# Conv-output scratch layout, staging tiles for the output-projection operands, pool lifetimes, and start-up slot order

A Trainium2 kernel in Tile, reviewed for correctness before it was run.

## The reference

~~~python
import jax, jax.numpy as jnp
from jax import lax
import numpy as np
D_MODEL = 1024
BATCH = 1
SEQ = 2048
DEPTH = 1
D_MIX = 2 * D_MODEL
D_MLSTM = D_MIX // 2
N_MLSTM_HEADS = 4
DV_HEAD = D_MLSTM // N_MLSTM_HEADS
DQK_HEAD = DV_HEAD // 2
D_QK = N_MLSTM_HEADS * DQK_HEAD
D_CONV = D_MIX - D_MLSTM
N_CONV_GROUPS = 16
CONV_WIDTH = 3
CHUNK = 64
EPS = 1e-6
SPLIT_SIZES = (D_QK, D_QK, D_MLSTM, D_MLSTM, D_MLSTM, N_MLSTM_HEADS, N_MLSTM_HEADS,
               D_CONV, D_CONV, D_CONV, D_CONV)
IN_COLS = 2 * D_QK + 3 * D_MLSTM + 2 * N_MLSTM_HEADS + 4 * D_CONV
kernel_name = "hymba_mlstm_shortconv_hybrid"
def _split_points():
    pts = []
    acc = 0
    for s in SPLIT_SIZES[:-1]:
        acc += s
        pts.append(acc)
    return tuple(pts)
def rms_norm(x, g):
    xf = x.astype(jnp.float32)
    y = xf * lax.rsqrt(jnp.mean(xf * xf, axis=-1, keepdims=True) + EPS)
    return (y * g.astype(jnp.float32)).astype(x.dtype)
def group_rms_norm(x, g, n_groups, out_dtype):
    shp = x.shape
    xf = x.astype(jnp.float32).reshape(shp[:-1] + (n_groups, shp[-1] // n_groups))
    xf = xf * lax.rsqrt(jnp.mean(xf * xf, axis=-1, keepdims=True) + EPS)
    return (xf.reshape(shp) * g.astype(jnp.float32)).astype(out_dtype)
def mlstm_chunkwise(q, k, v, log_i, log_f):
    B_, H_, S_, dk = q.shape
    dv = v.shape[-1]
    nc = S_ // CHUNK
    def to_chunks(t):
        t = t.reshape((B_, H_, nc, CHUNK) + t.shape[3:])
        return jnp.moveaxis(t, 2, 0)
    qc = to_chunks(q.astype(jnp.float32))
    kc = to_chunks(k.astype(jnp.float32))
    vc = to_chunks(v.astype(jnp.float32))
    lic = to_chunks(log_i)
    bc = lax.cumsum(to_chunks(log_f), axis=3)
    causal = jnp.tril(jnp.ones((CHUNK, CHUNK), dtype=bool))
    def step(carry, xs):
        C, n, m = carry
        qx, kx, vx, li, b = xs
        D = b[..., :, None] - b[..., None, :] + li[..., None, :]
        D = jnp.where(causal, D, -jnp.inf)
        inter = b + m[..., None]
        m_comb = jnp.maximum(inter, jnp.max(D, axis=-1))
        Dw = jnp.exp(D - m_comb[..., None])
        inter_w = jnp.exp(inter - m_comb)
        s = jnp.einsum('bhtd,bhsd->bhts', qx, kx) * Dw
        num = (jnp.einsum('bhts,bhsv->bhtv', s, vx)
               + inter_w[..., None] * jnp.einsum('bhtd,bhdv->bhtv', qx, C))
        den = jnp.sum(s, axis=-1) + inter_w * jnp.einsum('bhtd,bhd->bht', qx, n)
        h = num / jnp.maximum(jnp.abs(den), jnp.exp(-m_comb))[..., None]
        bL = b[..., -1]
        a = bL[..., None] - b + li
        m_new = jnp.maximum(bL + m, jnp.max(a, axis=-1))
        decay = jnp.exp(bL + m - m_new)
        w = jnp.exp(a - m_new[..., None])
        kw = kx * w[..., None]
        C_new = decay[..., None, None] * C + jnp.einsum('bhsd,bhsv->bhdv', kw, vx)
        n_new = decay[..., None] * n + jnp.sum(kw, axis=2)
        return (C_new, n_new, m_new), h
    init = (jnp.zeros((B_, H_, dk, dv), jnp.float32),
            jnp.zeros((B_, H_, dk), jnp.float32),
            jnp.zeros((B_, H_), jnp.float32))
    _, hs = lax.scan(step, init, (qc, kc, vc, lic, bc))
    return jnp.moveaxis(hs, 0, 2).reshape(B_, H_, S_, dv)
def causal_depthwise_conv(u, w):
    S_ = u.shape[1]
    up = jnp.pad(u, ((0, 0), (CONV_WIDTH - 1, 0), (0, 0)))
    y = w[0] * up[:, 0:S_]
    for j in range(1, CONV_WIDTH):
        y = y + w[j] * up[:, j:j + S_]
    return y
def hybrid_layer(x, g_pre, g_post, w_in, b_i, b_f, g_head, conv_w, g_conv, w_out):
    B_, S_, _ = x.shape
    h = rms_norm(x, g_pre)
    proj = jnp.einsum('bsd,de->bse', h, w_in)
    q, k, v, o, z_m, i_pre, f_pre, u, gate_b, gate_c, z_c = jnp.split(
        proj, _split_points(), axis=-1)
    def heads(t, dh):
        return t.reshape(B_, S_, N_MLSTM_HEADS, dh).transpose(0, 2, 1, 3)
    qh = heads(q, DQK_HEAD) * (DQK_HEAD ** -0.5)
    kh = heads(k, DQK_HEAD)
    vh = heads(v, DV_HEAD)
    log_i = (i_pre.astype(jnp.float32) + b_i.astype(jnp.float32)).transpose(0, 2, 1)
    log_f = jax.nn.log_sigmoid(
        f_pre.astype(jnp.float32) + b_f.astype(jnp.float32)).transpose(0, 2, 1)
    hm = mlstm_chunkwise(qh, kh, vh, log_i, log_f)
    hm = hm.transpose(0, 2, 1, 3).reshape(B_, S_, D_MLSTM)
    hm = group_rms_norm(hm, g_head, N_MLSTM_HEADS, x.dtype)
    y_m = jax.nn.silu(z_m) * jax.nn.sigmoid(o) * hm
    conv = causal_depthwise_conv(gate_c * u, conv_w)
    y_c = jax.nn.silu(z_c) * group_rms_norm(gate_b * conv, g_conv, N_CONV_GROUPS, x.dtype)
    mix = jnp.concatenate([y_m, y_c], axis=-1)
    out = jnp.einsum('bse,ed->bsd', mix, w_out)
    return x + rms_norm(out, g_post)
def setup_inputs(seed: int = 0) -> dict:
    key = jax.random.key(seed)
    ks = jax.random.split(key, 11)
    x = jax.random.normal(ks[0], (BATCH, SEQ, D_MODEL), jnp.float32)
    norm_pre = 1.0 + 0.02 * jax.random.normal(ks[1], (DEPTH, D_MODEL), jnp.float32)
    norm_post = 1.0 + 0.02 * jax.random.normal(ks[2], (DEPTH, D_MODEL), jnp.float32)
    w_in = jax.random.normal(ks[3], (DEPTH, D_MODEL, IN_COLS), jnp.float32) * (D_MODEL ** -0.5)
    b_igate = 0.1 * jax.random.normal(ks[4], (DEPTH, N_MLSTM_HEADS), jnp.float32)
    b_fgate = (jnp.linspace(3.0, 6.0, N_MLSTM_HEADS, dtype=jnp.float32)[None, :]
               + 0.1 * jax.random.normal(ks[5], (DEPTH, N_MLSTM_HEADS), jnp.float32))
    head_norm = 1.0 + 0.02 * jax.random.normal(ks[6], (DEPTH, D_MLSTM), jnp.float32)
    conv_w = jax.random.normal(ks[7], (DEPTH, CONV_WIDTH, D_CONV), jnp.float32) * (CONV_WIDTH ** -0.5)
    conv_norm = 1.0 + 0.02 * jax.random.normal(ks[8], (DEPTH, D_CONV), jnp.float32)
    w_out = jax.random.normal(ks[9], (DEPTH, D_MIX, D_MODEL), jnp.float32) * (D_MIX ** -0.5)
    return {"x": x, "norm_pre": norm_pre, "norm_post": norm_post, "w_in": w_in,
            "b_igate": b_igate, "b_fgate": b_fgate, "head_norm": head_norm,
            "conv_w": conv_w, "conv_norm": conv_norm, "w_out": w_out}
def reference(x, norm_pre, norm_post, w_in, b_igate, b_fgate, head_norm, conv_w, conv_norm, w_out):
    for l in range(DEPTH):
        x = hybrid_layer(x, norm_pre[l], norm_post[l], w_in[l], b_igate[l], b_fgate[l],
                         head_norm[l], conv_w[l], conv_norm[l], w_out[l])
    return x
_drawn_inputs = setup_inputs
def setup_inputs(seed=0):
    import zlib
    import numpy as np
    out = dict(_drawn_inputs(seed))
    spreads = {}
    factors = {'norm_post': 11.309, 'b_igate': 64.0, 'head_norm': 34.611, 'conv_norm': 21.082}
    for name, (base, spread) in spreads.items():
        noise = np.random.default_rng([zlib.crc32(name.encode()), seed]).standard_normal(out[name].shape)
        drawn = base * np.exp(spread * noise) if base else spread * noise
        out[name] = __import__('jax').numpy.asarray(drawn.astype(out[name].dtype))
    for name, factor in factors.items():
        out[name] = (out[name] * factor).astype(out[name].dtype)
    return out
~~~

## The kernel before

This version passed the check below.

Parts that the change does not touch are left out, as marked.

~~~python
from collections import defaultdict
from contextlib import ExitStack
import concourse.bass as bass
import concourse.tile as tile
from concourse import mybir
from concourse.masks import make_identity
from concourse._compat import with_exitstack
F32 = mybir.dt.float32
F32R = mybir.dt.float32r
AF = mybir.ActivationFunctionType
ALU = mybir.AluOpType
PSUM = bass.MemoryType.PSUM
DRAM = bass.MemoryType.DRAM
P = 128
SEQ = 2048
DM = 1024
KT = DM // P
KH = KT // 2
NH = 4
DV = 256
HT = 1024
Q = 512
NC = HT // P
EPS = 1e-6
NEG = -1.0e30
VW = DV + 2
NPAIR = 32
NT = SEQ // P
NOUT = NT // 2
NG = NC // 2
SCALE = float(P) ** -0.5
NPROD = 7
NSTART = 2 * NPROD
PAIRS = (
    [(kind, h) for h in range(NH) for kind in ("qk", "v")]
    + [(kind, j) for g in range(NH) for kind, j in (("uc", 2 * g), ("uc", 2 * g + 1), ("bb", g), ("zz", g))]
    + [("oz", e) for e in range(2 * NH)]
)
def pair_columns(kind, i):
    return {
        "qk": (i * P, 512 + i * P),
        "v": (1024 + i * DV, 1024 + i * DV + P),
        "oz": (2048 + i * P, 3072 + i * P),
        "uc": (4104 + i * P, 6152 + i * P),
        "bb": (5128 + 2 * i * P, 5128 + (2 * i + 1) * P),
        "zz": (7176 + 2 * i * P, 7176 + (2 * i + 1) * P),
    }[kind]
@with_exitstack
def hybrid_layer_kernel(
    ctx: ExitStack,
    tc: tile.TileContext,
    x: bass.AP,
# ... lines 53 to 56 left out
    g_pre_t: bass.AP,
    g_post: bass.AP,
    gate_bias: bass.AP,
    g_head: bass.AP,
# ... lines 61 to 63 left out
):
    nc = tc.nc
    ENGINES = (nc.tensor.engine, nc.vector.engine, nc.scalar.engine, nc.gpsimd.engine, nc.sync.engine)
    traced = {}
    def in_order(start=False):
        ins = nc.cur_bb.bb.instructions
        n = traced.pop("n", 0)
        for i in ins[n:]:
            if i.engine not in ENGINES:
                continue
            prev = traced.get(i.engine)
            if prev is not None and not start:
                tc.add_manual_dep(
                    i, prev,
                    mybir.DependencyInfo(mybir.DependencyClass.NoSync, mybir.DependencyReason.DATA),
                    reason="in_order")
            traced[i.engine] = i.name
        traced["n"] = len(ins)
    const = ctx.enter_context(tc.tile_pool(name="const", bufs=1))
    dram = ctx.enter_context(tc.tile_pool(name="dram", bufs=1, space=DRAM))
    def scratch(name, shape):
        return [dram.tile(shape, F32, name=f"{name}{i}") for i in range(2)]
    y_scr = scratch("y_scr", [8, P, HT])
    h_scr = scratch("h_scr", [NH, NC, 2, P, P])
    g_scr = dram.tile([8, P, HT], F32, name="g_scr")
    graw_scr = scratch("graw_scr", [4, NH, HT])
    r_scr = dram.tile([HT], F32, name="r_scr")
    gate_scr = scratch("gate_scr", [2, NH, HT])
    qk_scr = [scratch("q_scr", [NH, P, HT]), scratch("k_scr", [NH, P, HT])]
    kt_scr = scratch("kt_scr", [NH, HT, P])
    v_scr = scratch("v_scr", [NH, HT, DV])
    row_scr = scratch("row_scr", [2, NH, HT])
    rstd_scr = dram.tile([NC, P], F32, name="rstd_scr")
    hop_scr = dram.tile([NPROD, P, KH, Q], F32, name="hop_scr")
    w_scr = dram.tile([NPAIR, 4, P, Q], F32, name="w_scr")
    o_scr = scratch("o_scr", [8, P, HT])
    wo_scr = [dram.tile([NPROD, P, KH, Q], F32, name=f"wo_scr{i}") for i in range(2)]
    c_scr = dram.tile([NT, P, DM], F32, name="c_scr")
    eps = const.tile([P, 1], F32, name="eps")
    nc.vector.memset(eps, EPS)
    tiny = const.tile([P, 1], F32, name="tiny")
    nc.scalar.activation(tiny, eps, AF.Sqrt)
    ident = const.tile([P, P], F32, name="ident")
    make_identity(nc, ident)
    cmask = const.tile([P, P], F32, name="cmask")
    nc.gpsimd.memset(cmask, 0.0)
    nc.gpsimd.affine_select(
        out=cmask, in_=cmask, compare_op=ALU.is_ge, fill=NEG, base=0,
        pattern=[[1, P]], channel_multiplier=-1,
    )
    zero = const.tile([P, P], F32, name="zero")
    nc.vector.memset(zero, 0.0)
    ones = const.tile([P, P], F32, name="ones")
    nc.vector.memset(ones, 1.0)
    mhalf = const.tile([P, 16], F32, name="mhalf")
    nc.vector.memset(mhalf, -0.5)
    gh = const.tile([P, KT], F32, name="gh")
    gc = const.tile([P, KT], F32, name="gc")
    gp = const.tile([P, KT], F32, name="gp")
    cw = const.tile([P, KT, 3], F32, name="cw")
    gb = const.tile([P, 2], F32, name="gb")
    halo = const.tile([P, KT, 2], F32, name="halo")
    nc.vector.memset(halo, 0.0)
    mcar = const.tile([NH, 1], F32, name="mcar")
    nc.vector.memset(mcar, 0.0)
    state = [const.tile([P, VW], F32, name=f"state{h}") for h in range(NH)]
    vH = const.tile([P, 2, VW], F32R, name="vH")
    vL = const.tile([P, 2, VW], F32R, name="vL")
# ... lines 132 to 135 left out
    rs = const.tile([P, NC], F32, name="rs")
    rs0 = const.tile([P, NC], F32, name="rs0")
    GW = 100
    wgt = const.tile([P, KT, GW], F32R, name="wgt")
    nc.vector.tensor_copy(wgt.rearrange("p k f -> p (k f)"), zero[:, 0:1].broadcast_to([P, KT * GW]))
    cpool = ctx.enter_context(tc.tile_pool(name="cpool", bufs=1, side="right"))
    wp = ctx.enter_context(tc.tile_pool(name="wp", bufs=5, side="right"))
    tpool = ctx.enter_context(tc.tile_pool(name="tpool", bufs=10))
    hpool = ctx.enter_context(tc.tile_pool(name="hpool", bufs=1, side="right"))
    sm = ctx.enter_context(tc.tile_pool(name="sm", bufs=2))
    rawp = ctx.enter_context(tc.tile_pool(name="rawp", bufs=9))
    pps = ctx.enter_context(tc.tile_pool(name="pps", bufs=4, space=PSUM))
    ps = ctx.enter_context(tc.tile_pool(name="ps", bufs=1, space=PSUM))
    def t5(name, dtype=F32):
        return tpool.tile([P, Q], dtype, tag="t5", name=name)
    def c4(tag, name, shape=None, dtype=F32):
        return cpool.tile(shape or [P, HT], dtype, tag=tag, name=name, bufs=2 if tag == "cv" else 1)
    def hop_tile(j, part, name, dtype=F32R):
        return hpool.tile([P, KH, Q], dtype, tag=f"h{j}{part}", name=name)
# ... lines 155 to 163 left out
    EVAC, WEIGHT, STORE, OTHER = range(4)
    agenda = defaultdict(list)
    clock = [0]
    seq = [0]
    def on(slot, fn, level=OTHER):
        seq[0] += 1
        agenda[max(slot, clock[0])].append((level, seq[0], fn))
    def later(d, fn, level=OTHER):
        on(clock[0] + d, fn, level)
    def store(dst, src, d=1):
        later(d, lambda: nc.sync.dma_start(dst, src), STORE)
    def run_slot():
        while agenda[clock[0]]:
            agenda[clock[0]].sort(key=lambda e: e[:2])
            agenda[clock[0]].pop(0)[2]()
        clock[0] += 1
        in_order()
    hops = {}
    wops = {}
    wraw = {}
    wsrc = {}
    TWO = [(0, 2 + c, j) for c, j in (
        (0, 0), (1, 0), (0, 3), (1, 3), (0, 1), (0, 2), (1, 1), (0, 4), (1, 2), (0, 5), (1, 4), (0, 6), (1, 5), (1, 6))]
    wseq = TWO + [(hf, n, j) for hf in range(2) for n in range(NPAIR) if hf or n > 3 for j in range(NPROD)]
    wseq += [(hf, n, j) for hf in (2, 3) for n in range(NOUT) for j in range(NPROD)]
    RAW = (0, None, None, 1, None, 3, None)
    SUM = (None, 2, 1, None, 0, None, 3)
    def y_quarter(pas, t, half):
        src = (y_scr, o_scr)[pas][t // NC]
        return src[4 * half : 4 * half + 4, :, t % NC * P : (t % NC + 1) * P].rearrange("e p t -> p e t")
    def load_raw(key, src):
        t = rawp.tile([P, Q], F32, tag="raw", name="wraw")
        nc.sync.dma_start(t if len(src.shape) == 2 else t.rearrange("p (e t) -> p e t", t=P), src)
        wraw[key] = t
    def kept(hf, n):
        return hf == 1 and n > 1
    def sub(out_, a, b):
        nc.vector.tensor_tensor(out_, a, b, ALU.subtract)
    def w_load(i):
        hf, n, j = wseq[i]
        if kept(hf, n):
            load_raw((hf, n, j), wt[n, RAW[j]] if SUM[j] is None else w_scr[n, SUM[j]])
            return
        for q in ((0,), (2,), (3,), (1,), (), (), ())[j]:
            load_raw((hf, n, q), wt[n, q] if hf < 2 else y_quarter(hf - 2, 2 * n + q // 2, q % 2))
    def w_sum(i):
        hf, n, j = key = wseq[i]
# ... lines 211 to 213 left out
        A = {q: wraw.get((hf, n, q)) for q in range(4)}
# ... lines 215 to 217 left out
        if j == 1:
            t = rawp.tile([P, Q], F32, tag="raw", name="s3")
            sub(t, A[0], A[2])
        elif j == 2:
            nc.vector.tensor_tensor(A[2], A[2], A[3], ALU.add)
            sub(A[0], A[2], A[0])
            t = A[0]
        elif j == 4:
            t = A[2]
        else:
            t = A[1]
            sub(t, A[1], A[0])
# ... lines 230 to 232 left out
        if hf == 0:
            store(w_scr[n, SUM[j]], t)
    def w_high(i):
        W = wp.tile([P, 2, KH, P], F32R, tag="w", name="w")
# ... lines 237 to 241 left out
    def plan_weights():
        for i in range(len(wseq)):
            s = NSTART + i
            for d, fn in ((8, w_load), (3, w_low), (4, w_high), (5, w_sum)):
                on(s - d, lambda i=i, fn=fn: fn(i), WEIGHT)
# ... lines 247 to 254 left out
    S = {}
    def seg(qd):
        return slice(Q * qd, Q * qd + Q)
    def in_sbuf(src, psum):
# ... lines 259 to 325 left out
    def conv_0(j, cu):
        cv = c4("cv", "cv")
        S["cv", j % 2] = cv
        nc.scalar.activation(cv, cu[:, 0:HT], AF.Copy, scale=cw[:, j, 0:1])
        nc.vector.tensor_copy(halo[:, j, :], cu[:, HT : HT + 2])
        for tap in (1, 2):
            later(tap, lambda tap=tap: nc.vector.scalar_tensor_tensor(
                cv, cu[:, tap : HT + tap], cw[:, j, tap : tap + 1], cv, ALU.mult, ALU.add))
    def take_bb(hf, g, ch, qd, src, psum):
        cv = S["cv", ch]
        if (ch, qd) == (0, 0):
            S["red"] = sm.tile([P, HT // 32], F32, tag="red", name="red", bufs=1)
        def mult():
            nc.vector.tensor_tensor(cv[:, seg(qd)], src, cv[:, seg(qd)], ALU.mult)
            later(1, square)
        def square():
            sq = t5("sq")
            nc.scalar.activation(sq, cv[:, seg(qd)], AF.Square)
            other = S.pop(("sq", qd), None)
            if other is None:
                S["sq", qd] = sq
            else:
                later(1, lambda: group_stat(g, qd, sq, other))
        if psum:
            mult()
        else:
            later(1, mult)
    def group_stat(g, qd, sq, other):
        red = S["red"][:, 16 * qd : 16 * qd + 16]
# ... lines 355 to 358 left out
        rstd(red, 1.0 / 64.0)
        later(3, lambda: group_norm(g, qd, red))
    def rstd(t, scale):
        nc.gpsimd.tensor_scalar(t, t, scale, EPS, ALU.mult, ALU.add)
        nc.gpsimd.tensor_tensor(t, t, mhalf[:, 0 : t.shape[-1]], ALU.pow)
    def group_norm(g, qd, red):
        bc = t5("bc")
        nc.vector.transpose(bc, red[:, :, None].broadcast_to([P, Q // 32, 32]))
        for ch in range(2):
            cv = S["cv", ch][:, seg(qd)]
            j = 2 * g + ch
            nc.vector.scalar_tensor_tensor(cv, cv, gc[:, j : j + 1], bc, ALU.mult, ALU.mult)
    def take_zz(hf, g, ch, qd, src, psum):
        def silu():
            sg = sigmoid(src)
            later(1, lambda: gate_zz(hf, g, ch, qd, src, sg))
        if psum:
            silu()
        else:
            later(1, silu)
    def gate_zz(hf, g, ch, qd, src, sg):
        cv = S["cv", ch][:, seg(qd)]
        nc.vector.tensor_tensor(sg, src, sg, ALU.mult)
        nc.vector.tensor_tensor(sg, sg, cv, ALU.mult)
        store(y_scr[hf][2 * g + ch][:, seg(qd)], sg)
    TAKE = {"qk": take_qk, "v": take_v, "oz": take_oz, "uc": take_uc, "bb": take_bb, "zz": take_zz}
    def part_store(n, ch, qd, src, psum):
        store(c_scr[2 * n + ch][:, seg(qd)], in_sbuf(src, psum))
    def part_load(n, ch, qd):
        S["pc", ch, qd] = t5("pc")
        nc.sync.dma_start(S["pc", ch, qd], c_scr[2 * n + ch][:, seg(qd)])
    def row_take(n, ch, qd, src, psum):
        t = 2 * n + ch
        end = n == NOUT - 1
        o = S["ot", t, qd] = op.tile([P, Q], F32, tag="ot", name="ot", bufs=4)
        nc.vector.tensor_tensor(o, src, S.pop(("pc", ch, qd)), ALU.add)
        full = ("oss", t) in S
        if not full:
            S["oss", t] = op.tile([P, 2], F32, tag="oss", name="oss", bufs=4)
        ss = S["oss", t][:, qd : qd + 1]
        if full != end:
            S["xr", t] = op.tile([P, DM], F32, tag="xr", name="xr")
            nc.sync.dma_start(S["xr", t], x[t * P : (t + 1) * P, :])
        def square():
            nc.scalar.activation(t5("junk"), o, AF.Square, accum_out=ss)
        def scale():
            nc.vector.tensor_tensor(o, o, S["gpost"][:, seg(qd)], ALU.mult)
        if not end:
            later(1, square)
            later(2, scale)
            if full:
                later(1, lambda: row_rstd(t))
                later(3, lambda: row_out(t))
            return
        square()
# ... lines 414 to 419 left out
    def row_rstd(t):
        a, b = (S["oss", t][:, qd : qd + 1] for qd in range(2))
        nc.gpsimd.tensor_tensor(a, a, b, ALU.add)
        rstd(a, 1.0 / DM)
    def row_out(t):
        xr, r = S.pop(("xr", t)), S.pop(("oss", t))[:, 0:1]
        for qd in (1, 0):
            o, dst = S.pop(("ot", t, qd)), out[t * P : (t + 1) * P, seg(qd)]
            nc.vector.scalar_tensor_tensor(o, o, r, xr[:, seg(qd)], ALU.mult, ALU.add)
            store(dst, o, 0 if t >= NT - 2 else 1)
    TAKE_OUT = (part_store, row_take)
    def bank_(name):
        return pps.tile([P, Q], F32, tag="pp", name=name)
    def products(hf, n, d_bank):
        bank = {}
        sb = {}
        def take(ch, qd, src, psum=False):
            if hf > 1:
                TAKE_OUT[hf - 2](n, ch, qd, src, psum)
# ... lines 439 to 441 left out
        def evac(j):
# ... lines 443 to 461 left out
            else:
                take(0, 1, bank["Y"], True)
        def step(j):
            if j < 2:
                bank["XD"[j]] = (bank_, d_bank)[j]("u" + "XD"[j])
# ... lines 467 to 469 left out
        return step
    def pair(hf, n):
        step = products(hf, n, bank_)
        for j in range(NPROD):
            step(j)
    def two_pairs():
        steps = {n: products(0, n, lambda name: ps.tile([P, Q], F32, tag="n", name=name, bufs=2)) for n in (2, 3)}
# ... lines 477 to 485 left out
    def gate_proj(terms):
        bank = ps.tile([P, Q], F32, tag="n", name="gate", bufs=2)[:GW]
# ... lines 488 to 497 left out
    def plan_gates(hf, s, scaled):
        W32 = HT * NH // P
        wide = lambda a: a.rearrange("h (c q) -> (h c) q", q=W32)
        f, li, e, d, s2, pz = (
            sm.tile([P, W32], F32, tag="g" + n, name="g" + n, bufs=1) for n in ("f", "li", "e", "d", "s2", "p"))
        R = {}
        def load():
            R["raw"] = sm.tile([P, 4, W32], F32, tag="graw", name="graww", bufs=1)
            for i in range(4):
                nc.sync.dma_start(R["raw"][:, i], wide(graw_scr[hf][i]))
            if scaled:
                R["r"] = sm.tile([P, W32], F32, tag="gr", name="gr", bufs=1)
# ... lines 510 to 576 left out
        def cols():
            pt = ps.tile([P, 2, NC, NH], F32, tag="g", name="gcol")
# ... lines 579 to 582 left out
        def cols_take():
            col = sm.tile([P, 2, NC, NH], F32, tag="col", name="col", bufs=2)
# ... lines 585 to 597 left out
    def plan_group(hf, h, g, s):
        st = {}
        ts = slice(2 * P * g, 2 * P * g + 2 * P)
        C = state[h]
        def load():
            st["qk"] = ml.tile([P, 2, 2, P], F32, tag="qk", name="qk")
            for i in range(2):
                nc.sync.dma_start(flat(st["qk"][:, i]), qk_scr[i][hf][h][:, ts])
            st["kT"] = ml.tile([P, 2, P], F32, tag="kT", name="kT")
            nc.sync.dma_start(st["kT"], kt_scr[hf][h][ts].rearrange("(c p) d -> p c d", p=P))
            st["v"] = ml.tile([P, 2, DV], F32, tag="v", name="vraw")
            nc.sync.dma_start(st["v"], v_scr[hf][h][ts].rearrange("(c p) d -> p c d", p=P))
            for i, key in enumerate(("R", "iw")):
                st[key] = ml.tile([P, 2, P], F32, tag=key, name=key, bufs=1 + i)
# ... lines 612 to 618 left out
        def weights_1():
            split_l(vH[:, :, :DV], vL[:, :, :DV], st["v"])
            nc.scalar.activation(st["R"], st["R"], AF.Exp)
            st["ss"] = sm.tile([P, 2], F32, tag="hss", name="hss")
        def scores():
            q, k = st["qk"][:, 0], st["qk"][:, 1]
            pt = st["sT"] = ps.tile([P, 2, P], F32, tag="s", name="sT")
# ... lines 626 to 635 left out
        def high(key):
            H = ml.tile([P, 2, P], F32R, tag=key + "H", name=key + "H")
            L = ml.tile([P, 2, P], F32R, tag=key + "L", name=key + "L")
# ... lines 639 to 649 left out
        def state_high():
            cH = ml.tile([P, VW], F32R, tag="cH", name="cH")
            cL = ml.tile([P, VW], F32R, tag="cL", name="cL")
# ... lines 653 to 656 left out
        def chunk(c):
            vc = (vH[:, c, :], vL[:, c, :])
            of = lambda key: tuple(t[:, c, :] for t in st[key])
            pn = st["n", c] = ps.tile([P, VW], F32, tag="n", name="num", bufs=2)
# ... lines 661 to 663 left out
            if not last(c):
                pu = st["u", c] = ps.tile([P, VW], F32, tag="n", name="upd", bufs=2)
# ... lines 666 to 670 left out
        def update(c):
# ... lines 672 to 676 left out
            rd = st["rd", c] = sm.tile([P, 1], F32, tag="rd", name="rd")
# ... lines 678 to 681 left out
        def readout(c):
            if not last(c):
                state_high()
            nb = st["num", c] = ml.tile([P, DV], F32, tag="num", name="numsb", bufs=2)
# ... lines 686 to 691 left out
        def out_():
            hT = ml.tile([P, 2, 8, 32], F32, tag="hT", name="hT")
# ... lines 694 to 714 left out
    def norm_fin():
        rstd(rs, 1.0 / DM)
        def turn():
            pt = ps.tile([NC, P], F32, tag="g", name="rsT")
            nc.tensor.transpose(pt, rs, ident)
            def go():
                rr = sm.tile([NC, P], F32, tag="rsrow", name="rsrow", bufs=1)
                nc.vector.tensor_copy(rr, pt)
                store(rstd_scr, rr)
            later(1, go)
        later(2, turn)
    def norm_bc():
        S["rb"] = c4("rb", "rstdbc")
        nc.sync.dma_start(S["rb"], rstd_scr.rearrange("c t -> (c t)")[None].broadcast_to([P, HT]))
    def hop_load(k):
        S["b", k] = []
        for half in range(2):
            t = c4("cv", "hb")
            nc.sync.dma_start(t, xt[half * KH + k, :, HT:])
            S["b", k].append(t)
    def hop_make(k):
        b1, b2 = S.pop(("b", k))
        B0, B1, B2, B3 = b1[:, seg(0)], b1[:, seg(1)], b2[:, seg(0)], b2[:, seg(1)]
        T = {}
        def put(j, t):
            store(hop_scr[j][:, k, :], t)
        def norm(half, t):
            kk = half * KH + k
            nc.vector.scalar_tensor_tensor(t, t, gp[:, kk : kk + 1], S["rb"], ALU.mult, ALU.mult)
        def first():
# ... lines 745 to 750 left out
        def third():
            tt = c4("cu", "hT12", [P, 2, Q])
            T[1], T[2] = tt[:, 0], tt[:, 1]
            sub(T[1], B1, B0)
# ... lines 755 to 761 left out
            put(1, T[3])
            put(5, T[4])
        for d, fn in enumerate((first, second, third, fourth)):
            later(d, fn)
    STAGE = ("cv", "cv", "cu", "rb")
    def hop_source(pas, j):
        if pas == 1:
            return hop_scr[j]
        half, ch = {0: (0, 0), 3: (1, 0), 6: (1, 1)}.get(j, (None, None))
        if half is None:
            return wo_scr[pas - 2][j]
        r = WOUT0[pas - 2] + half * KH * P
        return wout[r : r + KH * P, seg(ch)].rearrange("(e p) c -> p e c", p=P)
    def hop_fill(pas, m):
        j, half = divmod(m, 2)
        t = c4(STAGE[m % 4], "hst", [P, 2, Q])
        ks = slice(2 * half, 2 * half + 2)
        nc.sync.dma_start(t, hop_source(pas, j)[:, ks, :])
        return j, ks, t
    def hop_high(pas, m):
        j, ks, t = S["fill", pas, m]
        if m % 2 == 0:
            hops[pas, j] = (hop_tile(j, "H", f"hH{j}"), hop_tile(j, "L", f"hL{j}"))
        split_h(hops[pas, j][0][:, ks], t)
    def hop_low(pas, m):
        j, ks, t = S.pop(("fill", pas, m))
        H, L = hops[pas, j]
        split_l(H[:, ks], L[:, ks], t)
    def start():
        nc.sync.dma_start(gp, g_pre_t)
        r0 = hop_tile(5, "L", "xs", F32)
        r1 = hop_tile(5, "H", "xs", F32)
        r2 = [c4("cv", "xs", [P, 2, Q]) for _ in range(2)]
        r3 = c4("cu", "xs", [P, 2, Q])
        r3t = [t5("xs") for _ in range(2)]
        rb = c4("rb", "rb0")
        U = {b: (hop_tile(j, "H", f"uH{b}"), hop_tile(j, "L", f"uL{b}"))
             for b, j in ((0, 3), (2, 6), (1, 2), (3, 4))}
        def raw(b, k, n=1):
            if b < 2:
                return (r0, r1)[b][:, k : k + n]
            if b == 2:
                return r2[k // 2][:, k % 2 : k % 2 + n]
            return r3[:, k : k + n] if k < 2 else r3t[k - 2][:, None, :]
        def load(b, k):
            nc.sync.dma_start(raw(b, k)[:, 0], xt[(b // 2) * KH + k, :, seg(b % 2)])
        def col(b, k):
            kk = (b // 2) * KH + k
# ... lines 810 to 812 left out
        def u_low(b, k):
            H, L = U[b][0][:, k], U[b][1][:, k]
# ... lines 815 to 817 left out
        def rows_load(i):
            if i % 2 == 0:
                xt_[i // 2] = hop_tile(i // 4, "HL"[i // 2 % 2], "xrows", F32)
            nc.sync.dma_start(flat(xt_[i // 2])[:, i % 2 * DM : i % 2 * DM + DM], x[i * P : (i + 1) * P, :])
        def squares(i):
            t = flat(xt_[i // 2])[:, i % 2 * DM : i % 2 * DM + DM]
            nc.scalar.activation(t, t, AF.Square, accum_out=rs0[:, i : i + 1])
        def inverse(qd):
            rstd(rs0[:, 4 * qd : 4 * qd + 4], 1.0 / DM)
        def diagonal(qd):
            dg[qd] = t5("dg")
            for i in range(4):
# ... lines 830 to 832 left out
        def spread(qd):
            ssq[qd] = ps.tile([P, Q], F32, tag="g", name="ssq")
            nc.tensor.matmul(ssq[qd], ones, dg[qd], start=True, stop=True)
        def spread_take(qd):
            nc.scalar.copy(rb[:, seg(qd)], ssq[qd])
        def norm(b):
            for k in range(KH):
                t = raw(b, k)[:, 0]
                nc.vector.scalar_tensor_tensor(t, t, col(b, k), rb[:, seg(b % 2)], ALU.mult, ALU.mult)
        def parts(*bs):
            return ((0, 2), (2, 1), (3, 1)) if 3 in bs else ((0, 2), (2, 2))
        def diff(o, a, b):
            for k, n in parts(o, a, b):
                sub(raw(o, k, n), raw(a, k, n), raw(b, k, n))
        def fill(j, b, which=slice(None)):
            if (0, j) not in hops:
                hops[0, j] = hop_tile(j, "H", f"hH{j}"), hop_tile(j, "L", f"hL{j}")
            H, L = hops[0, j]
            for k, n in parts(b)[which]:
                split(H[:, k : k + n], L[:, k : k + n], raw(b, k, n))
        A = {}
        def weights(n, q):
            if n == 0 and q < 3:
                W = wp.tile([P, 2, KH, P], F32R, tag="w", name="w")
            else:
                W = startw.tile([P, 2, KH, P], F32R, tag=f"w{n}{q}", name="w")
            split(flat(W[:, 0]), flat(W[:, 1]), wraw.pop((0, n, q)))
            A[n, q] = (W[:, 0], W[:, 1])
        def plain_k(bank, n, ch, qd, half, k):
            (wH, wL), (bH, bL) = A[n, 2 * ch + half], U[2 * half + qd]
            first, end = (half, k) == (0, 0), (half, k) == (1, KH - 1)
            nc.tensor.matmul(bank, wH[:, k, :], bH[:, k, :], start=first, stop=False)
            nc.tensor.matmul(bank, wH[:, k, :], bL[:, k, :], start=False, stop=False)
            nc.tensor.matmul(bank, wL[:, k, :], bH[:, k, :], start=False, stop=end)
        def plain(n, ch, qd):
            bank = bank_("u")
            for half in range(2):
                for k in range(KH):
                    plain_k(bank, n, ch, qd, half, k)
            return bank
        def plain_copy(bank):
            t = t5("u")
            nc.scalar.copy(t, bank)
            return t
        def plain_take(n, ch, qd, bank, t=None):
            t = t or t5("u")
            nc.vector.tensor_tensor(t, bank, rb[:, seg(qd)], ALU.mult)
            kind, i = PAIRS[n]
            slow = NSTART + 8 + 2 * ch + qd - clock[0] if kind == "v" else 0
            later(slow, lambda: TAKE[kind](0, i, ch, qd, t, False))
        load(0, 0)
        load_raw((0, 0, 0), wt[0, 0])
        load(0, 1)
        load_raw((0, 0, 2), wt[0, 2])
        load(0, 2)
        load(0, 3)
        load_raw((0, 0, 1), wt[0, 1])
        load(2, 0)
        load_raw((0, 0, 3), wt[0, 3])
        for k in range(1, KH):
            load(2, k)
        for q in range(4):
            load_raw((0, 1, q), wt[1, q])
        nc.sync.dma_start(gb, gate_bias)
        S["wg"] = sm.tile([P, KT, 8], F32, tag="wgraw", name="wgraw", bufs=1)
        nc.sync.dma_start(S["wg"], wg)
        for i in range(4):
            rows_load(i)
        for b in (1, 3):
            for k in range(KH):
                load(b, k)
        for i in range(4, NC):
            rows_load(i)
        for dst, src in ((gh, g_head), (cw, conv_w), (gc, g_conv)):
            nc.sync.dma_start(dst, src)
        warm = ps.tile([P, 2, P], F32, tag="s", name="warm")
        for _ in range(16):
            nc.tensor.matmul(warm[:, 0, :], ones, zero, start=True, stop=True)
        banks = [bank_("u") for _ in range(2)]
        for half in range(2):
            for k in range(KH):
                u_high(2 * half, k)
                u_low(2 * half, k)
                if k == 0:
                    weights(0, half)
                    weights(0, 2 + half)
                for ch in range(2):
                    plain_k(banks[ch], 0, ch, 0, half, k)
        for q in range(4):
            weights(1, q)
# ... lines 923 to 930 left out
        u_high(1, 1)
        diagonal(0)
        u_high(1, 2)
        u_high(1, 3)
# ... lines 935 to 939 left out
        spread_take(0)
        run_slot()
        gate = gate_proj(((U[0], 0), (U[2], 1)))
        for ch in range(2):
            plain_take(0, ch, 0, copies[ch], copies[ch])
        for ch in range(2):
            plain_take(1, ch, 0, p1[ch])
        gate_take(0, 0, gate)
        norm(0)
        for i in range(4, NC):
            squares(i)
        inverse(1)
        run_slot()
        p0 = [plain(0, 0, 1)]
        norm(2)
        diagonal(1)
        fill(0, 0)
        run_slot()
        p0.append(plain(0, 1, 1))
        spread(1)
        fill(3, 2)
        spread_take(1)
        run_slot()
        nc.sync.dma_start(r_scr.rearrange("(o t) -> o t", o=1), rb[0:1, :])
        p1 = [plain(1, 0, 1)]
        norm(1)
        run_slot()
        norm(3)
        run_slot()
        p1.append(plain(1, 1, 1))
        for ch in range(2):
            plain_take(0, ch, 1, p0[ch])
        run_slot()
        diff(0, 1, 0)
        run_slot()
        gate = gate_proj(((U[1], 0), (U[3], 1)))
# ... lines 976 to 980 left out
        run_slot()
        on(clock[0], lambda: fill(1, 1))
        on(clock[0], lambda: gate_take(0, 1, gate))
        run_slot()
        on(clock[0], lambda: diff(1, 3, 0))
        run_slot()
        on(NSTART + 2, lambda: diff(2, 2, 1))
        for i, (j, b, at) in enumerate(((2, 1, 0), (4, 0, 3), (5, 2, 5), (6, 3, 7))):
            on(NSTART + at, lambda j=j, b=b: fill(j, b, slice(0, 1)))
            on(NSTART + at + 1, lambda j=j, b=b: fill(j, b, slice(1, None)))
        assert clock[0] == NSTART
    WOUT0 = (HT, 0)
    def wo_make(p, k):
        R = {}
        def load():
            R["a"], R["b"] = c4("cv", "woa"), c4("cv", "wob")
            for half, key in enumerate("ab"):
                r = WOUT0[p] + (half * KH + k) * P
                nc.sync.dma_start(R[key], wout[r : r + P, :])
        def put(j, t):
            store(wo_scr[p][j][:, k, :], t)
        def first():
            B0, B1, B3 = R["a"][:, seg(0)], R["a"][:, seg(1)], R["b"][:, seg(1)]
            R["t"] = c4("cu", "woT12", [P, 2, Q])
            T1, T2 = R["t"][:, 0], R["t"][:, 1]
            sub(T1, B1, B0)
# ... lines 1007 to 1009 left out
        def second():
            B1, B2, B3 = R["a"][:, seg(1)], R["b"][:, seg(0)], R["b"][:, seg(1)]
            t = c4("rb", "woT34", [P, 2, Q])
            sub(t[:, 0], B3, B1)
            sub(t[:, 1], B2, R["t"][:, 1])
# ... lines 1015 to 1017 left out
    def o_make(t, half):
        es, ts = slice(4 * half, 4 * half + 4), slice(t * P, (t + 1) * P)
        R = {}
        view = lambda a: a.rearrange("p (e t) -> p e t", t=P)
        def load():
            R["h"], R["g"] = t5("yh"), t5("yg")
            for i in range(2):
                nc.sync.dma_start(
                    view(R["h"])[:, 2 * i : 2 * i + 2, :], h_scr[0][2 * half + i, t].rearrange("e p t -> p e t"))
            nc.sync.dma_start(view(R["g"]), g_scr[es, :, ts].rearrange("e p t -> p e t"))
        def mult():
            nc.vector.tensor_tensor(R["h"], R["h"], R["g"], ALU.mult)
            store(o_scr[0][es, :, ts].rearrange("e p t -> p e t"), view(R["h"]))
        return (0, load), (3, mult)
    U = NPAIR * NPROD
    OZ0 = 24 * NPROD
    in_order(True)
    plan_weights()
    sw = ExitStack()
    startw = sw.enter_context(tc.tile_pool(name="startw", bufs=1))
    start()
    sw.close()
    mlx = ExitStack()
    ml = mlx.enter_context(tc.tile_pool(name="ml", bufs=1, reuse_waits="tile"))
    plan_gates(0, 18, True)
    plan_gates(1, U + 9, False)
    for hf, first in enumerate((47, U + 36)):
        s = first - 10
        for i in range(NH * NG):
            s += 10
            while s % NPROD in (1, 3):
                s += 1
            plan_group(hf, *divmod(i, NG), s)
    for i in range(NC):
        on(60 + 10 * i, lambda i=i: norm_stat(i))
    on(150, norm_fin)
    on(OZ0 + 4, norm_bc)
    for k in range(KH):
        on(OZ0 + 10 + 9 * k, lambda k=k: hop_load(k))
        on(OZ0 + 15 + 9 * k, lambda k=k: hop_make(k))
        for p, s in enumerate((U + OZ0, 2 * U)):
            for d, fn in wo_make(p, k):
                on(s + 10 + 9 * k + d, fn)
    for i in range(2 * NC):
        for d, fn in o_make(*divmod(i, 2)):
            on(U + 40 + 8 * i + d, fn)
    def plan_fill(pas, end):
        for m in range(2 * NPROD):
            s = end - 6 + 11 * m // 14
            early = end - 10 if m < 4 else end - 6 + 11 * (m - 4) // 14 + 2
            def load(m=m):
                S["fill", pas, m] = hop_fill(pas, m)
            on(early, load)
            on(s, lambda m=m: hop_high(pas, m))
            on(s + 1, lambda m=m: hop_low(pas, m))
    OUT = NOUT * NPROD
    for pas, end in ((1, U), (2, 2 * U), (3, 2 * U + OUT)):
        plan_fill(pas, end)
    two_pairs()
    for n in range(4, NPAIR):
        pair(0, n)
    for n in range(NPAIR):
        pair(1, n)
        if n == 0:
            for qd, terms in enumerate((((0, 0), (3, 1)), ((0, 0), (4, 0), (6, 1)))):
                bank = gate_proj([(hops[1, j], lo) for j, lo in terms])
                later(0, lambda qd=qd, bank=bank: gate_take(1, qd, bank))
    mlx.close()
    op = ctx.enter_context(tc.tile_pool(name="op", bufs=2, reuse_waits="tile"))
    S["gpost"] = op.tile([P, DM], F32, tag="gpost", name="gpost", bufs=1)
    nc.sync.dma_start(S["gpost"], g_post.broadcast_to([P, DM]))
    for n in range(NOUT):
        s = 2 * U + OUT + n * NPROD
        for d, ch, qd in ((1, 0, 0), (2, 1, 1), (3, 1, 0), (4, 0, 1)):
            on(s + d, lambda n=n, ch=ch, qd=qd: part_load(n, ch, qd))
    for pas in (2, 3):
        for n in range(NOUT):
            pair(pas, n)
    while any(agenda.values()):
        run_slot()
def kernel(**inputs):
    import numpy as np
    import concourse.bacc as _bacc
    import concourse.tile as _tile
    from concourse import mybir as _mybir
    from concourse.bass_utils import run_bass_kernel_spmd as _run
    per_channel = lambda a: a.reshape(KT, P).T
    def pair_up(a):
        rest = a.shape[1:]
        a = a.reshape(4, 4, 2, 32, *rest)
        return a.swapaxes(1, 2).reshape(1024, *rest)
    w = np.asarray(inputs["w_in"])[0]
    wc = w[:, 4104:].T.reshape(4, 1024, DM)
    wc = np.concatenate([pair_up(p) for p in wc]).T
    w = np.concatenate([w[:, :4104], wc], axis=1)
    def quarters(kind, i):
        return np.stack([
            w[k * KH * P : (k + 1) * KH * P, c : c + P].reshape(KH, P, P).transpose(1, 0, 2).reshape(P, KH * P)
            for c in pair_columns(kind, i) for k in range(2)
        ])
    conv_w = np.asarray(inputs["conv_w"])[0]
    w_out = np.asarray(inputs["w_out"])[0]
    host = {
# ... lines 1121 to 1125 left out
        "g_pre_t": per_channel(np.asarray(inputs["norm_pre"])[0]),
        "g_post": inputs["norm_post"],
        "gate_bias": np.repeat(np.concatenate([inputs["b_igate"], inputs["b_fgate"]]), P // NH, axis=1).T,
        "g_head": per_channel(np.asarray(inputs["head_norm"])[0]),
        "conv_w": pair_up(conv_w.T).reshape(KT, P, 3).transpose(1, 0, 2),
        "g_conv": per_channel(pair_up(np.asarray(inputs["conv_norm"])[0])),
    }
    nc = _bacc.Bacc("TRN2", target_bir_lowering=False, num_devices=1, dynamic_dma_scratch_size=1024)
    arrays, args = {}, []
    for name, a in host.items():
        a = np.ascontiguousarray(a)
        arrays[f"in_{name}_dram"] = a
        args.append(nc.dram_tensor(f"in_{name}_dram", a.shape, _mybir.dt.from_np(a.dtype), kind="ExternalInput").ap())
    args.append(nc.dram_tensor("out_0_dram", (SEQ, DM), F32, kind="ExternalOutput").ap())
    with _tile.TileContext(nc) as tc:
        hybrid_layer_kernel(tc, *args)
    r = _run(nc, [arrays], core_ids=[0])
    return r.results[0]["out_0_dram"].reshape(1, SEQ, DM)
~~~

## The change

The conv branch's output scratch is laid out per token block, so that each quarter read back as a weight operand of the output projection is one contiguous block. Loads of the hop operands for passes 2 and 3 run further ahead: five tiles in a new `stage` pool join the four `cpool` tiles. `stage` takes the space of the finished mLSTM pool and is handed to the `op` pool during the first pair of the last pass. A few start-up takes and norm steps move to other slots to smooth the engines' load.

~~~diff
--- before.py
+++ after.py
@@ -82,9 +82,9 @@
     const = ctx.enter_context(tc.tile_pool(name="const", bufs=1))
     dram = ctx.enter_context(tc.tile_pool(name="dram", bufs=1, space=DRAM))
     def scratch(name, shape):
         return [dram.tile(shape, F32, name=f"{name}{i}") for i in range(2)]
-    y_scr = scratch("y_scr", [8, P, HT])
+    y_scr = scratch("y_scr", [NC, 2, P, 4, P])
     h_scr = scratch("h_scr", [NH, NC, 2, P, P])
     g_scr = dram.tile([8, P, HT], F32, name="g_scr")
     graw_scr = scratch("graw_scr", [4, NH, HT])
     r_scr = dram.tile([HT], F32, name="r_scr")
@@ -188,9 +188,11 @@
     wseq += [(hf, n, j) for hf in (2, 3) for n in range(NOUT) for j in range(NPROD)]
     RAW = (0, None, None, 1, None, 3, None)
     SUM = (None, 2, 1, None, 0, None, 3)
     def y_quarter(pas, t, half):
-        src = (y_scr, o_scr)[pas][t // NC]
+        if pas == 0:
+            return y_scr[t // NC][t % NC, half]
+        src = o_scr[t // NC]
         return src[4 * half : 4 * half + 4, :, t % NC * P : (t % NC + 1) * P].rearrange("e p t -> p e t")
     def load_raw(key, src):
         t = rawp.tile([P, Q], F32, tag="raw", name="wraw")
         nc.sync.dma_start(t if len(src.shape) == 2 else t.rearrange("p (e t) -> p e t", t=P), src)
@@ -379,9 +381,12 @@
     def gate_zz(hf, g, ch, qd, src, sg):
         cv = S["cv", ch][:, seg(qd)]
         nc.vector.tensor_tensor(sg, src, sg, ALU.mult)
         nc.vector.tensor_tensor(sg, sg, cv, ALU.mult)
-        store(y_scr[hf][2 * g + ch][:, seg(qd)], sg)
+        half, e = divmod(2 * g + ch, 4)
+        store(
+            y_scr[hf][4 * qd : 4 * qd + 4, half, :, e, :].rearrange("c p t -> p c t"),
+            sg.rearrange("p (c t) -> p c t", t=P))
     TAKE = {"qk": take_qk, "v": take_v, "oz": take_oz, "uc": take_uc, "bb": take_bb, "zz": take_zz}
     def part_store(n, ch, qd, src, psum):
         store(c_scr[2 * n + ch][:, seg(qd)], in_sbuf(src, psum))
     def part_load(n, ch, qd):
@@ -773,9 +778,13 @@
         r = WOUT0[pas - 2] + half * KH * P
         return wout[r : r + KH * P, seg(ch)].rearrange("(e p) c -> p e c", p=P)
     def hop_fill(pas, m):
         j, half = divmod(m, 2)
-        t = c4(STAGE[m % 4], "hst", [P, 2, Q])
+        i = m % (4 if pas == 1 else 9)
+        if i < 4:
+            t = c4(STAGE[i], "hst", [P, 2, Q])
+        else:
+            t = S["stage"].tile([P, 2, Q], F32, tag=f"st{i}", name="hst")
         ks = slice(2 * half, 2 * half + 2)
         nc.sync.dma_start(t, hop_source(pas, j)[:, ks, :])
         return j, ks, t
     def hop_high(pas, m):
@@ -877,10 +886,10 @@
         def plain_take(n, ch, qd, bank, t=None):
             t = t or t5("u")
             nc.vector.tensor_tensor(t, bank, rb[:, seg(qd)], ALU.mult)
             kind, i = PAIRS[n]
-            slow = NSTART + 8 + 2 * ch + qd - clock[0] if kind == "v" else 0
-            later(slow, lambda: TAKE[kind](0, i, ch, qd, t, False))
+            slot = {("v", 0, 0): 16, ("v", 0, 1): 19, ("v", 1, 0): 21, ("v", 1, 1): 23, ("qk", 1, 1): 15}
+            later(slot.get((kind, ch, qd), clock[0]) - clock[0], lambda: TAKE[kind](0, i, ch, qd, t, False))
         load(0, 0)
         load_raw((0, 0, 0), wt[0, 0])
         load(0, 1)
         load_raw((0, 0, 2), wt[0, 2])
@@ -951,14 +960,14 @@
         inverse(1)
         run_slot()
         p0 = [plain(0, 0, 1)]
         norm(2)
+        fill(0, 0)
+        run_slot()
+        p0.append(plain(0, 1, 1))
+        fill(3, 2)
         diagonal(1)
-        fill(0, 0)
-        run_slot()
-        p0.append(plain(0, 1, 1))
         spread(1)
-        fill(3, 2)
         spread_take(1)
         run_slot()
         nc.sync.dma_start(r_scr.rearrange("(o t) -> o t", o=1), rb[0:1, :])
         p1 = [plain(1, 0, 1)]
@@ -1063,9 +1072,15 @@
             on(U + 40 + 8 * i + d, fn)
     def plan_fill(pas, end):
         for m in range(2 * NPROD):
             s = end - 6 + 11 * m // 14
-            early = end - 10 if m < 4 else end - 6 + 11 * (m - 4) // 14 + 2
+            n = 4 if pas == 1 else 9
+            if m >= n:
+                early = end - 6 + 11 * (m - n) // 14 + 2
+            elif m < 4:
+                early = end - 11 + m // 2
+            else:
+                early = end - 7 + (m - 4) // 2
             def load(m=m):
                 S["fill", pas, m] = hop_fill(pas, m)
             on(early, load)
             on(s, lambda m=m: hop_high(pas, m))
@@ -1076,24 +1091,33 @@
     two_pairs()
     for n in range(4, NPAIR):
         pair(0, n)
     for n in range(NPAIR):
+        if n == NPAIR - 1:
+            mlx.close()
+            stx = ExitStack()
+            S["stage"] = stx.enter_context(tc.tile_pool(name="stage", bufs=1, reuse_waits="tile"))
         pair(1, n)
         if n == 0:
             for qd, terms in enumerate((((0, 0), (3, 1)), ((0, 0), (4, 0), (6, 1)))):
                 bank = gate_proj([(hops[1, j], lo) for j, lo in terms])
                 later(0, lambda qd=qd, bank=bank: gate_take(1, qd, bank))
-    mlx.close()
-    op = ctx.enter_context(tc.tile_pool(name="op", bufs=2, reuse_waits="tile"))
-    S["gpost"] = op.tile([P, DM], F32, tag="gpost", name="gpost", bufs=1)
-    nc.sync.dma_start(S["gpost"], g_post.broadcast_to([P, DM]))
     for n in range(NOUT):
         s = 2 * U + OUT + n * NPROD
         for d, ch, qd in ((1, 0, 0), (2, 1, 1), (3, 1, 0), (4, 0, 1)):
             on(s + d, lambda n=n, ch=ch, qd=qd: part_load(n, ch, qd))
-    for pas in (2, 3):
-        for n in range(NOUT):
-            pair(pas, n)
+    for n in range(NOUT):
+        pair(2, n)
+    step = products(3, 0, bank_)
+    for j in range(NPROD):
+        if j == 4:
+            stx.close()
+            op = ctx.enter_context(tc.tile_pool(name="op", bufs=2, reuse_waits="tile"))
+            S["gpost"] = op.tile([P, DM], F32, tag="gpost", name="gpost", bufs=1)
+            nc.sync.dma_start(S["gpost"], g_post.broadcast_to([P, DM]))
+        step(j)
+    for n in range(1, NOUT):
+        pair(3, n)
     while any(agenda.values()):
         run_slot()
 def kernel(**inputs):
     import numpy as np
~~~

## The check

The check is the build for the chip, then a run in the instruction-level simulator with its race detector on. The run must end, and the outputs must be finite and agree with the reference within bounds. The ways it can end:

A. it passes
B. a data race: two accesses to the same memory (SBUF, PSUM or DRAM) that nothing orders, a PSUM bank conflict among them
C. a semaphore race: a wait that different increments can meet, or an increment or clear that is not ordered with a wait and can change what the wait sees
D. deadlock or hang: instructions wait on each other for ever, whether the build finds the cycle, the simulator stops, or the run times out
E. NaN or inf turns up in an output or on the way
F. wrong values: finite, but they differ from the reference by more than the check allows
G. a read of memory that was never written or still holds another tile's data, or an access out of bounds
H. the build refuses the kernel: no space, an operand or instruction that the hardware rules do not allow, or a check of the builder such as low-precision accumulation
I. the chip stops the program with an error

## The review, before the run

**Slot clock.** `start()` ends at 14, `two_pairs` takes 14 slots and 28 pairs take 196. Half 1 therefore starts at U = 224, pass 2 at 448 and pass 3 at 504. `pair(1, 31)` starts at 441.

**Pool `stage` closing (least trusted).**
- For pass 3, `m = 13` gives `13 % 9 = 4`, so its tile is `st4`. It is loaded at 504-6+3+2 = 503.
- `hop_high` runs at 504-6+143//14 = 508 and `hop_low` at 509.
- `stx.close()` runs at `j == 4`, clock 508, before either. Two accesses are therefore traced after the pool is closed.
- `op` cannot open later if `evac(3)` calls `row_take` in slot 508, which is the likely reading.
- Tile's release of a tile depends on all its accessors. With `reuse_waits="tile"`, a tile of `op` over `st4` then waits for `hop_low`.
- `gpost` is the first 4 KB of `op` and `st4` the first 4 KB of `stage`, so the `gpost` DMA is the likely waiter.
- Cycle check: `gpost` blocks the sync queue until slot 509. Nothing visible up to `hop_low` needs a DMA issued after it. Weight loads for n=1 ran at 503 to 506, and the (0,0) `part_load` ran at 505. `scale` first reads `gpost` at 510. No cycle appears.
- If the builder forbids use after close, or fixes releases at the close, this fails at build or as an overwrite.

**Pool `ml` closing at 441 instead of 448.** The last group of half 1 has s = 418, so every access must fall within d ≤ 22. Its offsets are not shown. The gated `oz` take of pair 30 probably reads `h_scr[1]` near 439 to 441, which suggests the group ends by then. The first `stage` load is at 448-7 = 441, after the pool opens.

**Tile reuse in `hop_fill`.** For `m >= 9`, `early` is `s(m-9)+2` and the old tile's `hop_low` is at `s(m-9)+1`, so the order holds for m = 9 to 13. Tags `st4` to `st8` go from pass 2 to pass 3 with about 45 slots between.

**Pass 1, `early = end - 11 + m // 2`.**
- m = 0, 1 now load at 213, the slot of `fourth` for k = 3. `fourth` has the later sequence number, so the new `cv` load is traced before its reads.
- The load waits for VectorE; that is no cycle if T[3] and T[4] lie outside `cv`. If they were in place, their stores at 214 on the same queue would deadlock. Those lines are hidden; `wo_make` puts the same terms in a separate tile.
- m = 3 reads `hop_scr[1]`, whose k = 3 part is stored at 214 at level STORE, ahead of the load.

**Passes 2 and 3, `cv`.** `wo_make` k = 3 loads at 429, and the new fill comes 8 slots later at 437. Its planned steps have lower sequence numbers. `cu` and `rb` keep slot 438.

**`y_scr` layout.** The store writes `[c, half, p, e, t]` with `half, e = divmod(2g+ch, 4)`. The read `y_scr[t // NC][t % NC, half]` is `[P, 4, P]`, matching `p (e t)`. Both DMA sides are 128 × 4 × 128. Each block gets all four `e`. `o_scr` keeps its old path. Safe.

**Space.** `stage` is 5 × 4 KB = 20 KB. `op` holds 4 + 8 + 8 KB plus `oss` at the same stack position, so `stage` fits.

**Start-up.**
- `diagonal(1)` still follows `inverse(1)` and precedes `spread(1)`. `fill(3, 2)` still follows `norm(2)` and every use of `U[0]`.
- The v takes move from 22–25 to 16, 19, 21 and 23, which shortens their `t5` lives. One qk tile is held to 15.
- At slot 14 the long-lived `t5` tiles are two `r3t`, four v and one qk, 7 of 10. That is tight but plausible, since two-pair evacuation is only starting.

**Numerics.** The arithmetic is unchanged; only addresses and times move.

Chances: A 0.63, B 0.07, C 0.01, D 0.11, E 0.01, F 0.03, G 0.06, H 0.07, I 0.01.

Forecast: A.

## The result

The version deadlocked.

~~~text
DeadlockException: Deadlock detected!
  line 1164, in kernel: with _tile.TileContext(nc) as tc:
~~~

## The repair

A later version passed the same check. Against the failing version:

~~~diff
--- before.py
+++ after.py
@@ -774,34 +774,39 @@
             return hop_scr[j]
         half, ch = {0: (0, 0), 3: (1, 0), 6: (1, 1)}.get(j, (None, None))
         if half is None:
             return wo_scr[pas - 2][j]
         r = WOUT0[pas - 2] + half * KH * P
         return wout[r : r + KH * P, seg(ch)].rearrange("(e p) c -> p e c", p=P)
     def hop_fill(pas, m):
         j, half = divmod(m, 2)
         i = m % (4 if pas == 1 else 9)
-        if i < 4:
-            t = c4(STAGE[i], "hst", [P, 2, Q])
+        ks = slice(2 * half, 2 * half + 2)
+        if m == 13 and pas > 1:
+            parts = [(slice(k, k + 1), t5("hst")[:, None, :]) for k in (2, 3)]
+        elif i < 4:
+            parts = [(ks, c4(STAGE[i], "hst", [P, 2, Q]))]
         else:
-            t = S["stage"].tile([P, 2, Q], F32, tag=f"st{i}", name="hst")
-        ks = slice(2 * half, 2 * half + 2)
-        nc.sync.dma_start(t, hop_source(pas, j)[:, ks, :])
-        return j, ks, t
+            parts = [(ks, S["stage"].tile([P, 2, Q], F32, tag=f"st{i}", name="hst"))]
+        for ks, t in parts:
+            nc.sync.dma_start(t, hop_source(pas, j)[:, ks, :])
+        return j, parts
     def hop_high(pas, m):
-        j, ks, t = S["fill", pas, m]
+        j, parts = S["fill", pas, m]
         if m % 2 == 0:
             hops[pas, j] = (hop_tile(j, "H", f"hH{j}"), hop_tile(j, "L", f"hL{j}"))
-        split_h(hops[pas, j][0][:, ks], t)
+        for ks, t in parts:
+            split_h(hops[pas, j][0][:, ks], t)
     def hop_low(pas, m):
-        j, ks, t = S.pop(("fill", pas, m))
+        j, parts = S.pop(("fill", pas, m))
         H, L = hops[pas, j]
-        split_l(H[:, ks], L[:, ks], t)
+        for ks, t in parts:
+            split_l(H[:, ks], L[:, ks], t)
     def start():
         nc.sync.dma_start(gp, g_pre_t)
         r0 = hop_tile(5, "L", "xs", F32)
         r1 = hop_tile(5, "H", "xs", F32)
         r2 = [c4("cv", "xs", [P, 2, Q]) for _ in range(2)]
         r3 = c4("cu", "xs", [P, 2, Q])
         r3t = [t5("xs") for _ in range(2)]
         rb = c4("rb", "rb0")
         U = {b: (hop_tile(j, "H", f"uH{b}"), hop_tile(j, "L", f"uL{b}"))
@@ -1068,19 +1073,21 @@
             for d, fn in wo_make(p, k):
                 on(s + 10 + 9 * k + d, fn)
     for i in range(2 * NC):
         for d, fn in o_make(*divmod(i, 2)):
             on(U + 40 + 8 * i + d, fn)
     def plan_fill(pas, end):
         for m in range(2 * NPROD):
             s = end - 6 + 11 * m // 14
             n = 4 if pas == 1 else 9
-            if m >= n:
+            if m == 13 and pas > 1:
+                early = end + 1
+            elif m >= n:
                 early = end - 6 + 11 * (m - n) // 14 + 2
             elif m < 4:
                 early = end - 11 + m // 2
             else:
                 early = end - 7 + (m - 4) // 2
             def load(m=m):
                 S["fill", pas, m] = hop_fill(pas, m)
             on(early, load)
             on(s, lambda m=m: hop_high(pas, m))
~~~

## Which parts matter

Each of these was run through the same check:

- only the part of the repair at lines 783 to 798 (from `if i < 4:`) of the failing version: passed the check
- only the part of the repair at lines 1077 to 1077 (from `if m >= n:`) of the failing version: deadlocked, as before

## Why

**The tile that outlives its pool.** In pass 3 the load of `m = 13` takes a tile of the `stage` pool, because `i = m % (4 if pas == 1 else 9)` gives 4, which selects tag `st4`. With `end` = 2U + OUT = 504, its load runs in slot 504 - 6 + 3 + 2 = 503. `hop_high` runs in slot 504 - 6 + 143 // 14 = 508 and `hop_low` in slot 509.

The last pass begins at slot 504, so `if j == 4:` is reached when the clock stands at 508. There `stx.close()` ends the pool, `op` opens over its space, and `nc.sync.dma_start(S["gpost"], g_post.broadcast_to([P, DM]))` is traced.

No other `stage` tile is still in use then. The last one, `st8` for `m = 8`, has its `hop_low` in slot 505. Index `m = 12` lands in `cpool`.

**Waiter and holder in code order.** The waiter comes first: the first write to an `op` tile over the bytes of `st4`, traced at the close in slot 508 or soon after. The holder comes later: the release of `st4`, which depends on all its accessors, `hop_low` of slot 509 among them. An earlier instruction thus waits for a later one.

`in_order()` chains every engine, the sync queue included, to the traced order. Whatever follows the waiter on its engine is stuck behind it. If `hop_low`, or anything ahead of it on its engine, needs something stuck there, the wait is circular.

**The closing link is not pinned.** The message names no tile and no instruction. Two routes fit.
- If `gpost` lies over `st4`, its DMA blocks the sync queue. `part_load` of `(4, 0, 1)` falls in slot 508, behind it on that queue, and takes a `t5` tile. Tiles of one tag are first written in code order, so a later `t5` write waits too. An evacuation in slot 509 that writes a `t5` tile on the engine of `hop_low` would be ahead of `hop_low` and close the cycle.
- If an `ot` tile lies over `st4`, a `row_take` traced before `hop_low` would write it on VectorE. If `split_l` also uses VectorE, the cycle is direct.

The layout inside the pools, `evac` and `split_l` are not printed, so neither route is confirmed.

**What the repair does.** The part from `if i < 4:` (783 to 798) passed alone. Its decisive line is `if m == 13 and pas > 1:` with two `t5("hst")` tiles. `tpool` stays open, so no `stage` tile has an access after the close. The backward wait is gone, which is a cure. The changes to `hop_high` and `hop_low` only carry the list of parts.

The part at 1077, `early = end + 1`, deadlocked alone. It moves the load from 503 to 505 but leaves the tile in `st4`, with readers at 508 and 509. It is not needed for the check; in the full repair it shortens how long the two `t5` tiles are held.

The passing part also moves `m = 13` of pass 2, so the runs do not separate the passes. In pass 2 that tile is finished by slot 453, far from the close, so the arithmetic points to pass 3.

The `y_scr` layout, the start-up order and the earlier `mlx.close()` stand unchanged in the passing versions and are not the cause.

A smaller change would close `stage` only after slot 509, but `op` must exist for the first `row_take`, so it may not be possible; not run.

## On a chip

The deadlock was raised inside `with _tile.TileContext(nc) as tc:`, while the kernel was being built, so no program existed to reach a chip. The circular wait comes from the kernel's own order and, on the first route, also from Tile's rule on the slot order of one tag. The Trainium skill's "Debugging Trainium Hangs" lists an unsatisfiable set of dependencies as a cause of hangs, so on the second route, where the cycle is direct, a program with these waits would be expected to hang (not run).

## The review in hindsight

The review found the place, called it "least trusted", and counted slots 503, 508 and 509 correctly. It then stated "`gpost` blocks the sync queue until slot 509" and closed the matter with "No cycle appears." and only 0.11 for D.

The DMAs which that step names were all issued before the close: the weight loads at 503 to 506 and the `(0,0)` `part_load` at 505. The printed tuple `((1, 0, 0), (2, 1, 1), (3, 1, 0), (4, 0, 1))` puts another `part_load` in slot 508, behind `gpost` and holding a place in the `t5` order. The review does not mention it.

The review also settled on `gpost` as "the likely waiter" and left aside `row_take`'s `ot` tiles, written on VectorE from the same pool. The exact link is in unprinted lines. Still, a first write traced ahead of the last access that must free its space, under per-engine `in_order()` chains, was visible and should have moved the forecast towards D.

## What to carry to other kernels

When a pool is closed so that another can take its space, compute the last access of every tile, including the wrapped indices of a rotation, and compare it with the point of the close. A tile still read after the close can make an earlier write, to a new tile over its bytes, wait for a later instruction; with every engine held to code order that can become a cycle. Moving only the load of such a tile did not help here, while moving the tile to a pool that stays open did.
